# A change to a kernel

A Trainium2 kernel in raw Bass. Each change is traced through the code before it is run; then its result is given, and at the end why.

## The inputs

From the reference program:

~~~python
D_MODEL = 1024
BATCH = 1
SEQ = 512
DEPTH = 1
HEAD_DIM = 64
MIX_WIDTH = D_MODEL
NSA_WIDTH = MIX_WIDTH // 2
DSA_WIDTH = MIX_WIDTH - NSA_WIDTH
NSA_HEADS = NSA_WIDTH // HEAD_DIM
NSA_KV_HEADS = 2
NSA_KV_W = NSA_KV_HEADS * HEAD_DIM
DSA_HEADS = DSA_WIDTH // HEAD_DIM
DSA_KV_HEADS = 2
DSA_KV_W = DSA_KV_HEADS * HEAD_DIM
IDX_HEADS = 4
IDX_DIM = 64
CMP_BLOCK = 32
CMP_STRIDE = 16
CMP_HIDDEN = 256
SEL_BLOCK = 64
SEL_TOPN = 16
WINDOW = 512
DSA_TOPK_MAX = 256
ROPE_THETA = 10000.0
EPS = 1e-6
Q_BLOCK = 128
SEL_Q_BLOCK = 64
NEG = -1e30
FORCE = 1e6
ATTN_SCALE = HEAD_DIM ** -0.5
IN_WIDTHS = (NSA_WIDTH, NSA_KV_W, NSA_KV_W, NSA_KV_W, NSA_KV_W, NSA_KV_W, NSA_KV_W,
             3 * NSA_HEADS, NSA_WIDTH,
             DSA_WIDTH, DSA_KV_W, DSA_KV_W, IDX_HEADS * IDX_DIM, IDX_DIM, IDX_HEADS, DSA_WIDTH)
IN_COLS = sum(IN_WIDTHS)
DEPTH_2 = 2
CTX_LEN = 256
GRID_W = 64
N_MOD = 9
GROUP_W = 256
MIX_W = 4 * GROUP_W
FNET_HEADS = 4
FNET_HD = GROUP_W // FNET_HEADS
def setup_inputs(seed=0):
    out = dict(first_inputs(seed))
    for name, value in second_inputs(seed + 1).items():
        if name != "x":
            out[name + "_2"] = value
    return out
def setup_inputs(seed=0):
    import zlib
    import numpy as np
    out = dict(_drawn_inputs(seed))
    spreads = {}
    factors = {'norm_gain': 8.0,
     'nsa_q_gain': 8.0,
     'nsa_kc_gain': 30.849,
     'nsa_ks_gain': 8.0,
     'nsa_kw_gain': 8.0,
     'cmp_pe_k': 8.0,
     'cmp_k_b1': 29.246,
     'cmp_pe_v': 11.666,
     'cmp_v_b1': 64.0,
     'dsa_q_gain': 8.0,
     'dsa_k_gain': 8.0,
     'ctx_2': 200.0,
     'c_ctx_2': 66.968,
     'g_q_2': 200.0,
     'w_uq_2': 23.048,
     'g_kv_2': 200.0,
     'g_sgu_2': 200.0,
     'b_sgu_2': 200.0,
     's_pool_2': 175.488,
     'g_ffn2_2': 115.296,
     'b_ada_2': 5.333,
     'g_ffn1_2': 8.0,
     'w13_ffn1_2': 5.049,
     'w2_ffn1_2': 5.227,
     'g_mix_2': 19.602,
     'w_fnet_2': 64.0,
     'w_sgu_2': 3.789,
     'w_pool_2': 3.756,
     'w_ukv_2': 8.0}
    for name, (base, spread) in spreads.items():
        noise = np.random.default_rng([zlib.crc32(name.encode()), seed]).standard_normal(out[name].shape)
        drawn = base * np.exp(spread * noise) if base else spread * noise
        out[name] = jnp.asarray(drawn.astype(out[name].dtype))
    for name, factor in factors.items():
        out[name] = (out[name] * factor).astype(out[name].dtype)
    return out
~~~

## The kernel

This version passes the check below. Parts that the changes do not touch are left out, as marked.

~~~python
from contextlib import ExitStack, contextmanager
from itertools import count
import concourse.bass as bass
from concourse import mybir
P = 128
SERIAL = count()
F32 = mybir.dt.float32
F32R = mybir.dt.float32r
ALU = mybir.AluOpType
ACT = mybir.ActivationFunctionType
AX_X = mybir.AxisListType.X
D = 1024
KT = D // P
SEQ = 512
QT = SEQ // P
# ... lines 16 to 58 left out
TOK = SEQ + CTX
# ... lines 60 to 64 left out
GW = 256
MH = 4
QK_NOPE, QK_ROPE, V_HD = 64, 32, 64
QKW = QK_NOPE + QK_ROPE
Q_RANK, KV_RANK = 192, 128
# ... lines 70 to 76 left out
SPANS = [(0, SEQ), (SEQ, TOK)]
RING_W = 2048
class Tally:
    def __init__(self, sem, n=0):
        self.sem, self.n = sem, n
class Chain:
    def __init__(self, tally):
        self.t = tally
        self.eng = None
    def on(self, eng):
        self.eng = eng
        return self
    def mark(self, ins):
        ins.then_inc(self.t.sem, 1)
        self.t.n += 1
        return self.t.n
    def wait(self, n):
        self.eng.wait_ge(self.t.sem, n)
    def link(self, ins):
        self.wait(self.mark(ins))
class Core:
    def __init__(self, nc, ctx):
        self.nc, self.ctx = nc, ctx
        self.sems = {}
    def sb(self, name, shape, dt=F32):
        return self.ctx.enter_context(self.nc.sbuf_tensor(name, shape, dt))
    def tally(self, name):
        if name not in self.sems:
            self.sems[name] = Tally(self.ctx.enter_context(self.nc.semaphore(name)))
        return self.sems[name]
    def keep_warm(self, n, bank):
        for _ in range(n):
            self.nc.tensor.matmul(self.PS[:, bank, 0:P], self.ident[:], self.ident[:], start=True, stop=True)
@contextmanager
def scope(nc):
    with ExitStack() as st:
        yield lambda name, shape, dt=F32: st.enter_context(nc.sbuf_tensor(f"{name}_{next(SERIAL)}", shape, dt))
class Ring:
    def __init__(self, c, sb=None):
# ... lines 116 to 123 left out
        self.rounded = c.tally("w_rounded").sem
# ... lines 125 to 128 left out
        self.ahead = False
# ... lines 130 to 146 left out
        at = slice(m * RING_W // 2, (m + 1) * RING_W // 2)
# ... lines 148 to 189 left out
    c.PS = c.ctx.enter_context(nc.psum_tensor("PS", [P, 8, 512], F32))
    c.dve = Chain(c.tally("dve_step"))
    c.act = Chain(c.tally("act_step"))
    c.step = 0
# ... lines 194 to 196 left out
        def _(sp):
            sp.dma_start(c.ident[:], dram["identity"]).then_inc(const_in.sem, 16)
            sp.wait_ge(const_in.sem, 16)
        @block.vector
        def _(dve):
            nc.vector.memset(c.ones[:], 1.0 / D).then_inc(c.tally("w_split").sem, 2)
            nc.vector.memset(c.ones1[:], 1.0).then_inc(c.tally("w_used").sem, 2)
            nc.vector.memset(c.eps[:], EPS).then_inc(c.tally("psum_drained").sem, 2)
class Operand:
    def __init__(self, c, sb, n, tag, made=False):
        self.c, self.n = c, n
        self.hi, self.lo = sb(f"x_hi_{tag}", [P, KT, n], F32R), sb(f"x_lo_{tag}", [P, KT, n], F32R)
        self.ready = c.tally("x_ready")
        self.r0 = self.ready.n
        self.made = made
# ... lines 212 to 214 left out
        first, self.made = not self.made, True
        return first
    def wait(self, pe, k):
        pe.wait_ge(self.ready.sem, self.r0 + k + 1)
# ... lines 219 to 228 left out
        self.spans, self.gains, self.shifts = spans, gains, shifts
        self.sq, self.normed = normed, normed
# ... lines 231 to 279 left out
    def __init__(self, c, room, n_tok=TOK):
        self.nc, self.hT = c.nc, c.hT[:, :, 0:n_tok]
        self.total, self.sq = room[:, 0, 0:n_tok], room[:, 1:3, 0:n_tok]
        self.squared, self.added = c.tally("n_squared"), c.tally("n_added")
        self.b = {t: t.n for t in (self.squared, self.added)}
        self.squared.n += KT
        self.added.n += KT - 1
# ... lines 287 to 298 left out
    def __init__(self, c, sb, total, inv, banks, n_tok=TOK):
# ... lines 300 to 302 left out
        flat = c.PS[:].rearrange("p b n -> p (b n)")
        self.wide = flat[:, banks[2] * 512:banks[2] * 512 + n_tok]
        self.summed, self.rooted, self.spread, self.kept = (c.tally(n) for n in ("n_summed", "n_rooted", "v_spread", "v_kept"))
# ... lines 306 to 310 left out
        c, b, bank = self.c, self.b, self.banks
# ... lines 312 to 321 left out
    def scalar(self, act, meanwhile):
        c, b = self.c, self.b
        c.nc.scalar.activation(self.warm[:], c.eps[:], ACT.Sqrt)
        act.wait_ge(self.summed.sem, b[self.summed] + 1)
        c.nc.scalar.activation(self.roots[:], c.PS[:, self.banks[0], 0:2 * self.tt:2], ACT.Sqrt, bias=c.eps[:]).then_inc(self.rooted.sem, 1)
        meanwhile()
# ... lines 328 to 341 left out
    def __init__(self, c, sb, x, n, tag):
        super().__init__(c, sb, n, tag)
        self.x = x
        self.rounded = c.tally("x_rounded")
        self.b0 = self.rounded.n
        self.rounded.n += KT
    def wait_hi(self, pe, k):
        pe.wait_ge(self.rounded.sem, self.b0 + k + 1)
    def scalar(self, act, meanwhile):
        for k in range(KT):
            self.c.nc.scalar.activation(self.hi[:, k], self.x[:, k], ACT.Copy).then_inc(self.rounded.sem, 1)
            if k == 1:
                meanwhile()
# ... lines 355 to 361 left out
def opening(x, pe, products_of, finish, parts=(None,)):
# ... lines 363 to 398 left out
def project_rows(c, ring, x, w, col0, n_cols, tiles, out, after=None, beside=None, share=None):
    nc = c.nc
    hi, lo = x.hi, x.lo
# ... lines 402 to 406 left out
    for t0 in range(0, len(tiles), 4):
# ... lines 408 to 508 left out
    ring.ahead = after is not None
# ... lines 510 to 524 left out
    gain_in, squared, rooted, scaled, turned, rounded, split = (
        c.tally("lf_" + n).sem for n in ("gain_in", "squared", "rooted", "scaled", "turned", "rounded", "split"))
    with scope(nc) as sb:
        room = c.hT.rearrange("p k n -> p (k n)")
        rows, gain, sq = room[:, 0:QT * D].rearrange("p (t n) -> p t n", t=QT), room[:, QT * D:QT * D + D], room[:, QT * D + D:QT * D + 2 * D]
        ss, inv = sb("x_ss", [P, QT]), sb("x_inv", [P, QT])
        with nc.Block() as block:
            @block.sync
            def _(sp):
                for t in range(QT):
                    sp.dma_start(rows[:, t, :], dram["x"][t * P:(t + 1) * P, :]).then_inc(loaded[t], 16)
                    if t == 0:
                        sp.dma_start(gain, dram["norm_gain"]).then_inc(gain_in, 16)
                ring.load_ahead(sp, c.step, after)
# ... lines 539 to 588 left out
    ring.ahead = True
class TopK:
    ROUNDS = [(t, r) for t in range(1, QT) for r in range(TOPK // 8)]
    def __init__(self, c, scores, at, top):
        self.c, self.scores, self.at, self.top = c, scores, at, top
        self.done = 0
# ... lines 595 to 604 left out
def project_first(c, sb, ring, x, T, Q, KK, KL, Vx, rows, w1k, pe_t, tri, wi, topk, dram, share):
    nc = c.nc
    hi, lo = x.hi, x.lo
# ... lines 608 to 613 left out
    normed = [n for n in rotated if COL_TILES[n][0] in GAINED]
    tab_in, squared, summed, rooted, inverted, spread = (c.tally("fp_" + n).sem for n in ("tab_in", "squared", "summed", "rooted", "inverted", "spread"))
# ... lines 616 to 619 left out
    turned, stacked, split_done, key_ones = (c.tally("fp_" + n).sem for n in ("turned", "stacked", "split_done", "key_ones"))
    room = c.hT.rearrange("p k n -> p (k n)")
    X = room[:, 0:3 * SEQ].rearrange("p (q n) -> p q n", q=3)
    XS, A, sq = (room[:, i * SEQ:(i + 2) * SEQ].rearrange("p (q n) -> p q n", q=2) for i in (3, 5, 7))
    scored, relu, added, weighted = (c.tally("ix_" + n).sem for n in ("scored", "relu", "added", "weighted"))
    items = [(t, h) for t in range(1, QT) for h in range(IDX_HEADS)]
    R = [rows[:, m % 4, ROFF["z_n"] + SEQ // 2:ROFF["z_n"] + SEQ] if m < 4 else rows[:, m % 4, ROFF["z_d"]:ROFF["z_d"] + SEQ]
         for m in range(len(items))]
    cos, sin = sb("rot_cos", [P, SEQ]), sb("rot_sin", [P, SEQ])
# ... lines 629 to 910 left out
    ring.ahead = False
def compress(c, rows, T, KKc, KLc, Vc, topk, pe_t, tabs, w1k, gates, dram, share):
    nc = c.nc
# ... lines 914 to 920 stand in the diff
    with scope(nc) as sb:
        w1v = sb("cmp_w1", [P, NJ, CMP_HIDDEN])
# ... lines 923 to 926 left out
        cos, sin = sb("cmp_cos", [CMP_PAD, HD]), sb("cmp_sin", [CMP_PAD, HD])
        room = c.hT.rearrange("p k n -> p (k n)")
        S = room[:, 0:4 * SEQ].rearrange("p (i g n) -> p i g n", i=2, g=GROUPS)
        G = room[:, 4 * SEQ:8 * SEQ].rearrange("p (i j g c) -> p i j g c", i=2, j=NJ, g=GROUPS)
# ... lines 931 to 934 left out
        kraw, sq, A, B = (sb("cmp_" + x, [CMP_PAD, GROUPS, HD]) for x in ("kraw", "sq", "a", "b"))
        ss, rt, inv = (sb("cmp_" + x, [CMP_PAD, GROUPS]) for x in ("ss", "rt", "inv"))
        with nc.Block() as block:
            @block.sync
            def _(sp):
                for i, x in enumerate("kv"):
                    sp.dma_start(b1[:, i], dram[f"cmp_{x}_b1"]).then_inc(small_in, 16)
# ... lines 942 to 1029 left out
            def _(pool):
                nc.gpsimd.memset(G[:, :, :, :, N_CMP:CMP_PAD], 0.0).then_inc(zeroed, 1)
                pool.wait_ge(zeroed, 1)
                nc.gpsimd.memset(KLc[HD:HD + 4].bitcast(F32), 1.0).then_inc(zeroed, 1)
                pool.wait_ge(zeroed, 2)
                nc.gpsimd.memset(Vc[:], 1.0).then_inc(zeroed, 1)
            @block.vector
            def _(dve):
# ... lines 1038 to 1066 left out
                for a in range(2):
                    lo, hi = a * 32, a * 32 + 32
# ... lines 1069 to 1073 left out
                last.then_inc(normed, 1)
# ... lines 1075 to 1078 left out
                dve.wait_ge(kmoved, 1)
                ch.link(nc.vector.tensor_tensor(KLc[0:HD].rearrange("p g c -> p (g c)"), c.PS[0:HD, 4, 0:GROUPS * CMP_PAD],
                                                KKc[0:HD].rearrange("p g c -> p (g c)").bitcast(F32), ALU.subtract))
# ... lines 1082 to 1087 stand in the diff
        self.tiles = 1 if branch == "cmp" else t + 1
        self.keys = CMP_PAD if branch == "cmp" else (t + 1) * P
        self.head0 = HEAD_AT["q_d"] if branch == "dsa" else HEAD_AT["q_n"]
# ... lines 1091 to 1094 left out
def attend_first(c, sb, rows, O, Q, KK, KL, KKc, KLc, Vx, Vc, topk, tri, tabs, gates, dram, share):
    nc = c.nc
    order = [(t, b) for t in (3, 2, 0, 1) for b in (("cmp", "sel", "win", "dsa") if t == 0 else ("cmp", "sel", "win"))]
    units = [FirstUnit(t, b) for t, b in order + [(t, "dsa") for t in range(1, QT)]]
    n_units = len(units)
    rounds_at = [2, 4, 5, 1, 5, 5, 0, 0, 0, 0, 0, 1]
# ... lines 1101 to 1108 stand in the diff
    Mx = sb("row_max", [P, 3, GROUPS, 68])
    E = sb("exp_t", [P, 3, 512])
    OT = sb("o_turned", [66, GROUPS, 512])
# ... lines 1112 to 1114 left out
    chosen_mask = sb("chosen", [P, 9 * P], F32R)
    co, tmp = sb("co", [P, 2, HEADS]), sb("o_tmp", [P, 2, HEADS, HD])
# ... lines 1117 to 1120 left out
    items = [(i, g, kt) for i, u in enumerate(units) for g in range(GROUPS) for kt in range(u.tiles)]
    def wait_bank(pe, n):
        if n >= 2:
            pe.wait_ge(maxed, n - 1)
# ... lines 1125 to 1129 left out
    with nc.Block() as block:
        @block.sync
        def _(sp):
            ring = Ring(c)
            ring.load_ahead(sp, c.step, cols_step(ring, dram["w_out"], ALL_TILES))
            for i in range(n_units):
                share.load(sp, i)
        @block.tensor
        def _(pe):
# ... lines 1139 to 1168 left out
            def score(n):
                i, g, kt = items[n]
# ... lines 1171 to 1174 left out
                k_hi, k_lo = (KKc[:, g, keys], KLc[0:68, g, keys]) if u.branch == "cmp" else (KK[:, u.kv + g, keys], KL[0:68, u.kv + g, keys])
# ... lines 1176 to 1325 left out
        def _(dve):
# ... lines 1327 to 1351 left out
            def finish(i):
# ... lines 1353 to 1378 left out
            for i in range(n_units):
                k = units[i + 3].row_items if i + 3 < n_units else 0
                ahead = 2 * k // (first[i + 1] - first[i])
# ... lines 1382 to 1392 left out
                    maxes(i + 3, left, after)
                else:
                    for m in mine:
# ... lines 1396 to 1408 stand in the diff
    b = {t: t.n for t in (scored, masked, expd, turned, weighed, drained)}
# ... lines 1410 to 1417 stand in the diff
    first = [0]
    for u in units:
# ... lines 1420 to 1422 left out
    def s_ps(i, lo, hi):
        return c.PS[:].rearrange("p b n -> p (b n)")[:, s_banks[i % 2] * 512 + lo:s_banks[i % 2] * 512 + hi]
# ... lines 1425 to 1430 stand in the diff
        @block.tensor
        def _(pe):
            def score(i):
                u = units[i]
                if i >= 2:
# ... lines 1436 to 1442 stand in the diff
                pe.wait_ge(expd.sem, b[expd] + i + 1)
                if p >= NPT:
                    pe.wait_ge(moved[(p - NPT) % 2].sem, bm[(p - NPT) % 2] + (p - NPT) // 2 + 1)
# ... lines 1446 to 1448 left out
                last.then_inc(turned.sem, 1)
            def weigh(p):
                i, a, n = pieces[p]
                u = units[i]
                pe.wait_ge(moved[p % 2].sem, bm[p % 2] + p // 2 + 1)
                n_out = len(out_banks)
                if u.group >= n_out and (i == 0 or units[i - 1].group != u.group) and a == 0:
                    pe.wait_ge(drained.sem, b[drained] + u.group - n_out + 1)
                bank = out_banks[u.group % n_out]
# ... lines 1458 to 1461 left out
                last.then_inc(weighed.sem, 1)
# ... lines 1463 to 1547 left out
def project_cols(c, ring, x, w, tiles, spans, drain, after=None, wide=None, refill=None, share=None, warm=0, sums=None):
    nc = c.nc
    hi, lo = x.hi, x.lo
# ... lines 1551 to 1567 left out
    def squares(act, i):
        for d in (2 * i, 2 * i + 1):
            if d == len(tiles) - 2:
                act.wait_ge(half.sem, half0 + 2)
            else:
                act.wait_ge(ring.drained, s0 + i + 3)
            sums.square(act, d)
# ... lines 1575 to 1709 left out
    ring.ahead = after is not None
    ring.due = ring.ahead and sums is not None
def turn_rows(c, tiles, n_tok_tiles, out, ring=None, refill=None, share=None):
    nc = c.nc
    turned, rounded, split = c.tally("tr_turned"), c.tally("tr_rounded"), c.tally("tr_split")
    b = {t: t.n for t in (turned, rounded, split)}
    items = [(j, a, min(a + 4, n_tok_tiles)) for j in range(len(tiles)) for a in range(0, n_tok_tiles, 4)]
    with nc.Block() as block:
        @block.sync
        def _(sp):
            if refill:
                for i in range(2):
                    refill.load(sp, i)
            if share:
                share.load_conditions(sp)
                share.load(sp, 0)
# ... lines 1726 to 1775 left out
        self.at = 0
# ... lines 1777 to 1781 left out
    def __init__(self, ada, s, bufs, product, shares, finish, earlier=None):
# ... lines 1783 to 1819 left out
    def finish(self, dve, ch, some=None):
# ... lines 1821 to 1827 left out
        at = lambda l, v, m: ada.c.mod[:, l, v, m * KT:(m + 1) * KT]
# ... lines 1829 to 1838 left out
def first_block(c, dram):
    nc = c.nc
    O = c.hT.rearrange("p k n -> p (k n)")[:, 0:QT * D].rearrange("p (t n) -> p t n", t=QT)
    with scope(nc) as sb1:
        rows = sb1("first_rows", [P, QT, ROW_COLS])
# ... lines 1844 to 1849 left out
        room = c.hT.rearrange("p k n -> p (k n)")[:, 9 * SEQ:]
        tri, wi = room[:, 9 * P:10 * P], room[:, 10 * P:10 * P + QT * IDX_HEADS].rearrange("p (t h) -> p t h", t=QT)
        at = 10 * P + QT * IDX_HEADS
        topk = TopK(c, room[:, 0:9 * P], {1: 0, 2: 2 * P, 3: 5 * P}, room[:, at:at + 8])
        pe_t = room[:, at + 8:at + 8 + CMP_BLOCK].rearrange("p (i j) -> p i j", i=2)
        Q, KK, KL = sb1("Q", [P, N_ROT, SEQ], F32R), sb1("KK", [P, N_KEYS, SEQ], F32R), sb1("KL", [P, N_KEYS, SEQ], F32R)
# ... lines 1856 to 1874 left out
    def __init__(self, c, sb, dram):
        self.c = c
        self.rows = sb("refill", [P, 2, TT, 2 * P])
        self.src = [dram["x"].rearrange("(t p) n -> p t n", p=P), dram["ctx"].rearrange("(t p) n -> p t n", p=P)]
        self.loaded = [c.tally(f"rf_loaded{i}").sem for i in range(2)]
        self.turned, self.moved = c.tally("rf_turned").sem, c.tally("rf_moved").sem
# ... lines 1881 to 1909 left out
    def wait(self, dve, i):
        dve.wait_ge(self.moved, 3 * i + 3)
# ... lines 1912 to 1916 left out
        hi, lo = x.hi, x.lo
        refill = Refill(c, sb, dram)
        s_c, room = sb("ada_s", [P, 2, D]), sb("ada_room", [P, 3, D])
        share = AdaShare(c.ada, s_c, [room[:, i] for i in range(2)], room[:, 2], [1, 1, 1, 0], [(0, 0), (0, 1), (0, 2)])
        room = sb("first_squares", [P, 3, TOK])
# ... lines 1922 to 1941 left out
        self.items = []
# ... lines 1943 to 1946 left out
        self.at = {}
# ... lines 1948 to 1952 left out
        self.before = {}
# ... lines 1954 to 1968 left out
def ffn_seven(c, sb, ring, total, sums, w13, w2, gains, shifts, gates, spans, tag, after, spots, finish):
# ... lines 1970 to 1973 left out
    items, at = o.items, o.at
# ... lines 1975 to 1980 left out
        room = plain("plain_" + tag, [P, 2 * t_size + hid_size])
# ... lines 1982 to 1984 left out
    share = None
    if spots:
        product = sb("ada_product", [P, D])
        share = AdaShare(c.ada, sb("ada_s", [P, 2, D]), [sb("ada_w", [P, D])[:]], product[:], [1] * len(spots), finish)
# ... lines 1989 to 2002 left out
    flat = c.PS[:].rearrange("p b n -> p (b n)")
# ... lines 2004 to 2007 left out
    q_sum, q_hi, q_ready, q_used = c.tally("v_q_sum"), c.tally("v_q_hi"), c.tally("v_q_ready"), c.tally("v_q_used")
    snapped, posted, made = c.tally("v_snapped"), c.tally("v_posted"), c.tally("f_made")
# ... lines 2010 to 2020 left out
        bank = (2 + 2 * d) % 8 ^ (4 * turn)
# ... lines 2022 to 2059 left out
    with nc.Block() as block:
# ... lines 2061 to 2314 left out
        def _(dve):
# ... lines 2316 to 2385 left out
            def combine(j):
# ... lines 2387 to 2390 left out
                first = ch.mark(nc.vector.tensor_tensor(tt[:, 0], b12, b11, ALU.subtract))
# ... lines 2392 to 2485 left out
    ring.ahead = ring.due = after is not None
# ... lines 2487 to 2489 left out
class Loads:
    def __init__(self, c, name, pairs):
        self.t, self.pairs = c.tally(name), pairs
        self.t.n += 16 * len(pairs)
        self.n = self.t.n
    def issue(self, sp):
        for dst, src in self.pairs:
            sp.dma_start(dst, src).then_inc(self.t.sem, 16)
    def wait(self, eng):
        eng.wait_ge(self.t.sem, self.n)
# ... lines 2500 to 2503 left out
def mix_layer(c, ring, l, total, sums, dram, after, shares, finish, early):
    nc = c.nc
    last = l == LAYERS - 1
    spans = SPANS[:1] if last else SPANS
    n_out = spans[-1][1]
    n_tt = n_out // P
    mod = lambda v, m: c.mod[:, l, v, m * KT:(m + 1) * KT]
    with scope(nc) as sbm:
# ... lines 2512 to 2520 stand in the diff
            latent = Latent(c, l, sbo("latent_w", [P, Latent.SIZE]) if last else flat[:, 4 * TOK:4 * TOK + Latent.SIZE], dram)
            dft_head = sbo("dft_head", [P, 2 * P])
            head_in = Loads(c, "ft_head_in", [(dft_head[:], dram["dft_head"])])
            with scope(nc) as sbx:
                sq = mixf.rearrange("p k n -> p (k n)")[:, 0:4 * TOK].rearrange("p (k n) -> p k n", k=4)
# ... lines 2526 to 2547 left out
                project_cols(c, ring, x, w, kv + REST_TILES, SPANS, drain_in, rows_step(ring, w, OFF_G, 2 * GW),
                             len(kv) if last else None, share=share)
                project_rows(c, ring, x, w, OFF_G, 2 * GW, list(range(n_tt)), rows, cols_step(ring, dram["w_out_2"][l], ALL_TILES),
                             RankNorms(c, sbx, x, cqT, ckvT, spans, dram["g_q"][l], dram["g_kv"][l], [latent.loads, head_in]), share=rest)
# ... lines 2552 to 2559 stand in the diff
                mixing_tail(c, ring, ft, pl, gt, att, *back)
        x = Split(c, sbm, mixf, n_out, f"mix{l}")
# ... lines 2562 to 2569 left out
class Latent:
    SIZE = 4 * MH * QKW + 2 * MH * 64 + 2 * SEQ
    def __init__(self, c, l, room, dram):
# ... lines 2573 to 2581 left out
class RankNorms:
    def __init__(self, c, sb, x, cqT, ckvT, spans, g_q, g_kv, ahead):
# ... lines 2584 to 2593 left out
    def squares(self, act):
        for rows, y, spans, rank, gain, sq, inv, banks in self.jobs:
            n = spans[-1][1]
            self.c.nc.scalar.activation(sq[:, :, 0:n], y[:, :, 0:n], ACT.Square).then_inc(self.squared.sem, 1)
    def roots(self, act):
        act.wait_ge(self.summed.sem, self.b[self.summed] + 2)
        for rows, y, spans, rank, gain, sq, inv, banks in self.jobs:
# ... lines 2601 to 2603 left out
            last.then_inc(self.rooted.sem, 1)
    def tensor(self, pe, i):
        if i > 0:
            return
        for m, (rows, y, spans, rank, gain, sq, inv, banks) in enumerate(self.jobs):
            pe.wait_ge(self.squared.sem, self.b[self.squared] + m + 1)
# ... lines 2610 to 2613 left out
            last.then_inc(self.summed.sem, 1)
    def vector(self, dve, ch, i, n_steps):
        for m, (rows, y, spans, rank, gain, sq, inv, banks) in enumerate(self.jobs):
# ... lines 2617 to 2619 left out
            self.loads.wait(dve)
            dve.wait_ge(self.rooted.sem, self.b[self.rooted] + m + 1)
            ch.link(self.c.nc.vector.reciprocal(inv[:, 0:n], inv[:, 0:n]))
            for j in range(y.shape[1]):
# ... lines 2624 to 2637 stand in the diff
                items.append(("q", h, n, a, e))
                if n == 0:
                    items.append(("qs", h, n, a, e))
            for n, (a, e) in enumerate(SPANS):
                items.append(("k", h, n, a, e))
        for t in range(TT):
# ... lines 2644 to 2715 stand in the diff
        def finish(ch, g, rs, drained):
            ch.link(nc.vector.reciprocal(co[:], rs[:, MH * g:MH * (g + 1)]))
# ... lines 2718 to 2729 stand in the diff
        self.items = [(j, a, min(a + 4, n_tt)) for j in range(2) for a in range(0, n_tt, 4)]
        self.turned, self.moved = c.tally("tr_turned"), c.tally("tr_split")
        self.b = {t: t.n for t in (self.turned, self.moved)}
        for t in self.b:
            t.n += len(self.items)
    def tensor(self, rows, bank):
        for n, (j, a, e) in enumerate(self.items):
# ... lines 2737 to 2739 left out
            last.then_inc(self.turned.sem, 1)
    def scalar(self, act, bank):
        for n, (j, a, e) in enumerate(self.items):
            act.wait_ge(self.turned.sem, self.b[self.turned] + n + 1)
            self.c.nc.scalar.activation(self.out(j)[:, a * P:e * P], self.c.PS[:, bank + n, 0:(e - a) * P], ACT.Copy
                                        ).then_inc(self.moved.sem, 1)
    def wait_moved(self, pe):
        pe.wait_ge(self.moved.sem, self.b[self.moved] + len(self.items))
class Fourier:
    def __init__(self, c, sb, l, spans, fT, mixf, dram, head, head_in, seq):
# ... lines 2750 to 2772 left out
    def sequence(self, pe, i):
# ... lines 2774 to 2776 left out
        step = SEQ // (e - a)
        k0, k1 = a // P, e // P
# ... lines 2779 to 2789 left out
    def scalar(self, act, i):
        j, n = self.seq_items[i]
        a, e = self.spans[n]
        act.wait_ge(self.seq.sem, self.b[self.seq] + i + 1)
        self.c.nc.scalar.activation(self.F[:, j, a:e], self.c.PS[:, 4 + i, 0:e - a], ACT.Copy, scale=((e - a) * 64) ** -0.5
                                    ).then_inc(self.out.sem, 1)
# ... lines 2796 to 2804 left out
class Pooling:
# ... lines 2806 to 2817 left out
    def vector_sums(self, dve, ch):
        nc = self.c.nc
        Z, R = self.Z, self.S[0]
# ... lines 2821 to 2853 left out
        def _(sp):
            pl.loads.issue(sp)
# ... lines 2856 to 2872 left out
        def _(act):
            att_back.scalar(act, 4)
            ft.scalar(act, 0)
            gated_back.scalar(act, 0)
            for i in range(1, n_seq):
                ft.scalar(act, i)
                if i == 1:
                    ring.round(act, c.step + 1, (c.step + 1) // 2, (c.step + 1) % 2, RING_W)
        @block.vector
        def _(dve):
            ft.vector_heads(dve)
            gt.vector_out(dve, gated)
            pl.vector_sums(dve, c.dve.on(dve))
            ring.rest(dve, c.step + 1, (c.step + 1) // 2, (c.step + 1) % 2, RING_W)
            ft.vector_out(dve)
            pl.vector_out(dve)
    ring.second = True
class Gating:
    def __init__(self, c, n_tt, rows, mixf):
        self.c, self.n_tt, self.rows, self.mixf = c, n_tt, rows, mixf
        names = ("gelu", "squared", "rooted", "mixed", "summed", "gated")
        self.gelu, self.squared, self.rooted, self.mixed, self.summed, self.gated = (c.tally("sg_" + x) for x in names)
        counts = ((self.gelu, 1), (self.squared, 1), (self.rooted, 1), (self.mixed, n_tt), (self.summed, 1), (self.gated, n_tt))
# ... lines 2896 to 2903 stand in the diff
        self.gain_in = Loads(self.c, "sg_gain_in", [(self.gain[:], g)])
# ... lines 2905 to 2922 stand in the diff
            return
        if t == 0:
            self.gain_in.wait(nc.vector)
# ... lines 2926 to 2930 left out
    def tensor(self, pe, ft):
        nc, c, b = self.c.nc, self.c, self.b
        self.loads.wait(pe)
# ... lines 2934 to 2953 left out
def finish_output(c, dram, out):
    nc = c.nc
    g_in, stored, turned, rooted, scaled = (c.tally("o_" + x).sem for x in ("gain_in", "stored", "turned", "rooted", "scaled"))
    items = [(t, half) for t in range(QT) for half in range(2)]
    with scope(nc) as sb:
        gain = sb("g_final", [P, D])
        sq = sb("o_sq", [P, D])
        ss, inv, warm = sb("o_ss", [P, QT]), sb("o_inv", [P, QT]), sb("o_warm", [P, 1])
# ... lines 2962 to 2964 left out
            def _(pe):
                for n, (t, half) in enumerate(items):
                    for j in range(4):
                        last = nc.tensor.transpose(c.PS[:, n, j * P:(j + 1) * P], c.hT[:, 4 * half + j, t * P:(t + 1) * P], c.ident[:])
                    last.then_inc(turned, 1)
            @block.scalar
            def _(act):
                ch = c.act.on(act)
                nc.scalar.activation(warm[:], c.eps[:], ACT.Sqrt)
                for t in range(QT):
                    act.wait_ge(turned, 2 * t + 2)
                    ch.link(nc.scalar.activation(sq[:], c.PS[:, 2 * t:2 * t + 2, :].rearrange("p b n -> p (b n)"), ACT.Square, accum_out=ss[:, t:t + 1]))
                    nc.scalar.activation(ss[:, t:t + 1], ss[:, t:t + 1], ACT.Sqrt, bias=c.eps[:], scale=1.0 / D).then_inc(rooted, 1)
# ... lines 2978 to 2989 left out
            def _(sp):
                sp.dma_start(gain[:], dram["g_final"]).then_inc(g_in, 16)
                for n, (t, half) in enumerate(items):
                    at = slice(half * 512, half * 512 + 512)
                    sp.wait_ge(scaled, n + 1)
                    sp.dma_start(out[t * P:(t + 1) * P, at], rows[:, t, at]).then_inc(stored, 16)
                sp.wait_ge(stored, 16 * len(items))
# ... lines 2997 to 3148 left out
~~~

## The check

Each version is built for the chip and then run in the instruction-level simulator with its race detector on. The run must end, and the outputs must be finite and agree with the reference within bounds. A version can fail by a data race, a semaphore race, a deadlock, NaN or inf, wrong values, a read of memory that it has not written, or a refusal by the build. The simulator fills memory that was never written with NaN and refuses most reads of bytes that still belong to an earlier tile. The race detector takes semaphore waits and drains, with what follows from them, as order. Queue order serves between TensorE's matmuls and transposes, except in the row-tile case below; on another engine it does not order a compute instruction's write after an earlier compute instruction's read, whatever the distance. It also counts as data races, when nothing orders them, two engines on one PSUM bank and 32-partition quadrant, reads included; two matmuls from different row tiles of one tiling mode into one bank and quadrant; and two Pool instructions in which different Q7 cores both read or both write the same 16 partitions, the cores being counted from each operand's start partition. A wait on an engine's compute instruction covers its earlier compute instructions. Most reads of SBUF or PSUM bytes last written under another tensor's name are refused, padding included.

## Change 1, to the kernel above

~~~diff
--- before.py
+++ after.py
@@ -914,7 +914,9 @@
     w1_in, w2_in, small_in, tabs_in, kv_in = (c.tally("cmp_" + n).sem for n in ("w1_in", "w2_in", "small_in", "tabs_in", "wk_in"))
     zeroed, stacked, shifted, gathered = (c.tally("cmp_" + n).sem for n in ("zeroed", "stacked", "shifted", "gathered"))
     hid_done, silu_done, hid_turned, hid_moved, out_done = (c.tally("cmp_" + n).sem for n in ("hid", "silu", "hid_turned", "hid_moved", "out"))
-    squared, rooted, summed, normed, kturned, kmoved = (c.tally("cmp_" + n).sem for n in ("squared", "rooted", "summed", "normed", "kturned", "kmoved"))
+    norm_steps = [c.tally("rn_" + n) for n in ("squared", "rooted", "summed")]
+    squared, rooted, summed = (t.sem for t in norm_steps)
+    normed, kturned, kmoved = (c.tally("cmp_" + n).sem for n in ("normed", "kturned", "kmoved"))
     NJ = CMP_BLOCK // 2
     HT = CMP_HIDDEN // P
     GC = GROUPS * CMP_PAD
@@ -1082,6 +1084,8 @@
                 dve.wait_ge(out_done, 2)
                 ch.link(nc.vector.tensor_scalar(Vc[0:CMP_PAD, :, 0:HD], c.PS[0:CMP_PAD, 5, 0:GROUPS * HD].rearrange("p (g d) -> p g d", g=GROUPS),
                                                 valid[:], None, ALU.mult))
+    for t in norm_steps:
+        t.n += 1
 class FirstUnit:
     def __init__(self, t, branch):
         self.t, self.branch = t, branch
@@ -1101,8 +1105,10 @@
     sc_at = topk.at
     early = topk.done
     last_round = {t: TopK.ROUNDS.index((t, TOPK // 8 - 1)) for t in range(1, QT)}
-    names = ("rowed", "maxed", "turned", "moved", "copied", "spread", "scored", "expd", "weighed", "kept", "backed", "finished", "added", "rounded", "picked")
-    rowed, maxed, turned, moved, copied, spread, scored, expd, weighed, kept, backed, finished, added, rounded, picked = (
+    of_items = [c.tally("at_" + x) for x in ("scored", "expd", "weighed")]
+    scored, expd, weighed = (t.sem for t in of_items)
+    names = ("rowed", "maxed", "turned", "moved", "copied", "spread", "kept", "backed", "finished", "added", "rounded", "picked")
+    rowed, maxed, turned, moved, copied, spread, kept, backed, finished, added, rounded, picked = (
         c.tally("af_" + x).sem for x in names)
     QR = sb("qr", [P, 3, HEADS, P], F32R)
     Rv = sb("row_max_t", [P, 2, GROUPS, P])
@@ -1396,13 +1402,15 @@
                         select(m)
                 share.vector(dve, ch, i)
             finish(n_units - 1)
+    for t in of_items:
+        t.n += len(items)
 class Unit:
     def __init__(self, q, k, v, mask, group, at, scale, needs=0):
         self.q, self.k, self.v, self.mask, self.group, self.at, self.scale = q, k, v, mask, group, at, scale
         self.needs = needs
         self.keys = P * len(v)
         self.pieces = [(a, min(4, len(v) - a)) for a in range(0, len(v), 4)]
-def attend(c, sb, tag, units, s_banks, pt_banks, out_banks, finish, room, between=None, chosen=None, share=None):
+def attend(c, sb, tag, units, s_banks, pt_banks, out_banks, finish, room, between=None, chosen=None, share=None, ahead=None):
     nc = c.nc
     names = ["scored", "masked", "expd", "turned", "weighed", "drained"]
     scored, masked, expd, turned, weighed, drained = (c.tally("at_" + x) for x in names)
@@ -1410,8 +1418,9 @@
     moved = [c.tally("at_moved_even"), c.tally("at_moved_odd")]
     bm = [t.n for t in moved]
     most = max(u.keys for u in units)
-    S = sb("at_s_" + tag, [P, 2, most])
     NPT = len(pt_banks)
+    at_s = 3 * most + NPT * 512
+    S = room[:, at_s:at_s + 2 * most].rearrange("p (i n) -> p i n", i=2) if room.shape[1] >= at_s + 2 * most else sb("at_s_" + tag, [P, 2, most])
     E = room[:, 0:3 * most].rearrange("p (i n) -> p i n", i=3)
     PT = room[:, 3 * most:3 * most + NPT * 512].rearrange("p (i n) -> p i n", i=NPT)
     mx, rs = sb("at_mx_" + tag, [P, len(units)]), sb("at_rs_" + tag, [P, len(units)])
@@ -1425,6 +1434,8 @@
     with nc.Block() as block:
         @block.sync
         def _(sp):
+            if ahead:
+                ahead.issue(sp)
             if share:
                 for i in range(len(units)):
                     share.load(sp, i)
@@ -1436,7 +1447,8 @@
                     pe.wait_ge(masked.sem, b[masked] + i - 1)
                 for lo in range(0, u.keys, 512):
                     hi = min(u.keys, lo + 512)
-                    last = nc.tensor.matmul(s_ps(i, lo, hi), u.q, u.k(lo, hi), start=True, stop=True)
+                    for one, (q, k) in enumerate(((0, 0), (0, 1), (1, 0))):
+                        last = nc.tensor.matmul(s_ps(i, lo, hi), u.q[q], u.k[k][:, lo:hi], start=(one == 0), stop=(one == 2))
                 last.then_inc(scored.sem, 1)
             def turn(p):
                 i, a, n = pieces[p]
@@ -2512,9 +2524,9 @@
         mixf = sbm("mixf", [P, KT, n_out])
         with scope(nc) as sbo:
             fT = sbo("fT", [P, 2, n_out])
-            cqT = sbo("cqT", [96, 2, n_out])
-            ckvT = sbo("ckvT", [KV_RANK, 1, TOK])
-            krT = sbo("krT", [QKW, 2, TOK])
+            tables = sbo("latent_or_dft", [P, 2 * QT * SEQ])
+            cqT, ckvT, krT = (tables[0:n, at:at + k * m].rearrange("p (k n) -> p k n", k=k) for n, at, k, m in (
+                (96, 0, 2, n_out), (KV_RANK, 2 * n_out, 1, TOK), (QKW, 2 * n_out + TOK, 2, TOK)))
             Z = sbo("pool_z", [P, 2, ZL])
             rows = sbo("sgu_rows", [P, TT, 2 * GW])
             flat = mixf.rearrange("p k n -> p (k n)")
@@ -2552,8 +2564,8 @@
             gt = Gating(c, n_tt, rows, mixf)
             gt.mixing_room(sbo, dram["w_sgu_t"][l], dram["b_sgu_t"][l])
             att = sbo("att", [P, n_tt, MH * V_HD])
-            seq = FourierTables(c, sbo, l, dram)
-            attention_mixer(c, l, spans, cqT, ckvT, krT, att, dram, gt, latent, seq, flat)
+            seq = FourierTables(c, sbo, tables, l, dram)
+            attention_mixer(c, l, spans, cqT, ckvT, krT, att, dram, gt, latent, seq, flat, ring.plain[:, :, (c.step + 1) % 2])
             with scope(nc) as sb:
                 ft, pl = Fourier(c, sb, l, spans, fT, mixf, dram, dft_head, head_in, seq), Pooling(c, sb, l, spans, Z, mixf, dram)
                 back = [Turned(c, n_tt, lambda j: mixf[:, 2 + j], "att"), Turned(c, n_tt, lambda j: mixf[:, 4 + j], "sgu")]
@@ -2624,14 +2636,18 @@
                 last = ch.mark(self.c.nc.vector.scalar_tensor_tensor(y[:, j, 0:n], y[:, j, 0:n], gain[:, j:j + 1], inv[:, 0:n],
                                                                      ALU.mult, ALU.mult))
             ch.wait(last)
-def attention_mixer(c, l, spans, cqT, ckvT, krT, att, dram, gt, latent, seq, room):
+def attention_mixer(c, l, spans, cqT, ckvT, krT, att, dram, gt, latent, seq, room, idle):
     nc = c.nc
     n_out = spans[-1][1]
     with scope(nc) as sb:
-        qT, kT = sb("qT", [QKW, MH, n_out]), sb("kT", [QKW, MH, TOK])
+        q_hi, q_lo = sb("q_hi", [QKW, MH, n_out], F32R), sb("q_lo", [QKW, MH, n_out], F32R)
+        k_hi, k_lo = sb("k_hi", [QKW, MH, TOK], F32R), sb("k_lo", [QKW, MH, TOK], F32R)
         V = sb("v2", [P, TT, MH * V_HD])
         made, taken = c.tally("mla_made"), c.tally("mla_taken")
         m0, t0 = made.n, taken.n
+        q_made, q_rounded, q_rest, k_rounded, r_made, r_rounded = (c.tally("mla_" + x) for x in (
+            "q_made", "q_rounded", "q_rest", "k_rounded", "rope_made", "rope_rounded"))
+        b = {t: t.n for t in (q_made, q_rounded, q_rest, k_rounded, r_made, r_rounded)}
         items = []
         for h in range(MH):
             for n, (a, e) in enumerate(spans):
@@ -2644,72 +2660,118 @@
             items.append(("v", 0, t, t * P, (t + 1) * P))
         gt_at = len(items) // 2
         gt.norm_room(sb, dram["g_sgu_rows"][l])
-        with scope(nc) as tmp:
-            w_uq, w_uqs, w_ukv, cosT, sinT, loads = latent.w_uq, latent.w_uqs, latent.w_ukv, latent.cos, latent.sin, latent.loads
-            gt.square_room(tmp)
-            A, B = tmp("mla_a", [QKW, SEQ]), tmp("mla_b", [QKW, SEQ])
-            kr = room[0:QKW, 0:TOK]
-            with nc.Block() as block:
-                @block.sync
-                def _(sp):
-                    for ahead in (gt.gain_in, gt.loads, seq.loads):
-                        ahead.issue(sp)
-                @block.tensor
-                def _(pe):
-                    loads.wait(pe)
-                    for i, (what, h, n, a, e) in enumerate(items):
-                        if i >= 6:
-                            pe.wait_ge(taken.sem, t0 + i - 5)
-                        bank = c.PS[:, i % 6, :]
-                        if what in ("q", "qs"):
-                            wt = w_uq if what == "q" else w_uqs
-                            for j in range(2):
-                                last = nc.tensor.matmul(bank[0:QKW, 0:e - a], wt[:, j, h * QKW:(h + 1) * QKW], cqT[:, j, a:e],
-                                                        start=(j == 0), stop=(j == 1))
-                        elif what == "k":
-                            last = nc.tensor.matmul(bank[0:QK_NOPE, 0:e - a], w_ukv[:, h, 0, :], ckvT[:, 0, a:e], start=True, stop=True)
-                        else:
-                            last = nc.tensor.matmul(bank[:, 0:MH * V_HD], ckvT[:, 0, a:e], w_ukv[:, :, 1, :], start=True, stop=True)
-                        last.then_inc(made.sem, 1)
-                    c.keep_warm(5, 6)
-                @block.scalar
-                def _(act):
-                    gt.scalar(act)
-                @block.vector
-                def _(dve):
-                    ch = c.dve.on(dve)
-                    rope = slice(QK_NOPE, QKW)
-                    loads.wait(dve)
-                    ch.mark(nc.vector.tensor_tensor(A[rope], krT[rope, 0, 0:SEQ], cosT[rope], ALU.mult))
-                    ch.mark(nc.vector.tensor_copy(kr[rope, SEQ:TOK], krT[rope, 0, SEQ:TOK]))
-                    ch.link(nc.vector.tensor_tensor(B[rope], krT[rope, 1, 0:SEQ], sinT[rope], ALU.mult))
-                    ch.link(nc.vector.tensor_tensor(kr[rope, 0:SEQ], A[rope], B[rope], ALU.add))
-                    for i, (what, h, n, a, e) in enumerate(items):
-                        bank = c.PS[:, i % 6, :]
-                        dve.wait_ge(made.sem, m0 + i + 1)
-                        if what == "q" and n == 0:
-                            nc.vector.tensor_tensor(A[:], bank[0:QKW, 0:SEQ], cosT[:], ALU.mult).then_inc(taken.sem, 1)
-                            dve.wait_ge(taken.sem, t0 + i + 1)
-                        elif what == "qs":
-                            nc.vector.tensor_tensor(B[:], bank[0:QKW, 0:SEQ], sinT[:], ALU.mult).then_inc(taken.sem, 1)
-                            dve.wait_ge(taken.sem, t0 + i + 1)
-                            ch.link(nc.vector.tensor_tensor(qT[:, h, 0:SEQ], A[:], B[:], ALU.add))
-                        elif what == "q":
-                            nc.vector.tensor_copy(qT[:, h, a:e], bank[0:QKW, 0:e - a]).then_inc(taken.sem, 1)
-                        elif what == "k":
-                            nc.vector.tensor_copy(kT[0:QK_NOPE, h, a:e], bank[0:QK_NOPE, 0:e - a]).then_inc(taken.sem, 1)
-                            nc.vector.tensor_copy(kT[rope, h, a:e], kr[rope, a:e])
-                        else:
-                            nc.vector.tensor_copy(V[:, n, :], bank[:, 0:MH * V_HD]).then_inc(taken.sem, 1)
-                        if i == gt_at:
-                            gt.vector_sums(dve)
+        w_uq, w_uqs, w_ukv, cosT, sinT, loads = latent.w_uq, latent.w_uqs, latent.w_ukv, latent.cos, latent.sin, latent.loads
+        at_sq = TOK + n_out // P * GW
+        gt.square_room(room[:, TOK:at_sq])
+        A, B = (idle[0:QKW, 0, i * SEQ:(i + 1) * SEQ] for i in range(2))
+        qf = idle[0:QKW, 1, 0:2 * n_out].rearrange("p (i n) -> p i n", i=2)
+        rope = slice(QK_NOPE, QKW)
+        kr = room[0:QKW, 0:TOK]
+        with nc.Block() as block:
+            @block.sync
+            def _(sp):
+                for ahead in (gt.gain_in, gt.loads):
+                    ahead.issue(sp)
+            @block.tensor
+            def _(pe):
+                loads.wait(pe)
+                for i, (what, h, n, a, e) in enumerate(items):
+                    if i >= 6:
+                        pe.wait_ge(taken.sem, t0 + i - 5)
+                    bank = c.PS[:, i % 6, :]
+                    if what in ("q", "qs"):
+                        wt = w_uq if what == "q" else w_uqs
+                        for j in range(2):
+                            last = nc.tensor.matmul(bank[0:QKW, 0:e - a], wt[:, j, h * QKW:(h + 1) * QKW], cqT[:, j, a:e],
+                                                    start=(j == 0), stop=(j == 1))
+                    elif what == "k":
+                        last = nc.tensor.matmul(bank[0:QK_NOPE, 0:e - a], w_ukv[:, h, 0, :], ckvT[:, 0, a:e], start=True, stop=True)
+                    else:
+                        last = nc.tensor.matmul(bank[:, 0:MH * V_HD], ckvT[:, 0, a:e], w_ukv[:, :, 1, :], start=True, stop=True)
+                    last.then_inc(made.sem, 1)
+                c.keep_warm(5, 6)
+            @block.scalar
+            def _(act):
+                def round_k(h):
+                    for i, (what, at, n, a, e) in enumerate(items):
+                        if what == "k" and at == h:
+                            act.wait_ge(made.sem, m0 + i + 1)
+                            nc.scalar.activation(k_hi[0:QK_NOPE, h, a:e], c.PS[0:QK_NOPE, i % 6, 0:e - a], ACT.Copy
+                                                 ).then_inc(k_rounded.sem, 1)
+                def round_q(h):
+                    act.wait_ge(q_made.sem, b[q_made] + h + 1)
+                    if len(spans) > 1:
+                        act.wait_ge(taken.sem, t0 + max(i for i, x in enumerate(items) if x[0:2] == ("q", h)) + 1)
+                    nc.scalar.activation(q_hi[:, h, :], qf[:, h % 2, :], ACT.Copy).then_inc(q_rounded.sem, 1)
+                round_k(0)
+                round_q(0)
+                gt.gelus(act)
+                round_k(1)
+                round_q(1)
+                gt.squares(act)
+                round_k(2)
+                act.wait_ge(r_made.sem, b[r_made] + 1)
+                nc.scalar.activation(k_hi[rope], kr[rope, None, :].to_broadcast([QK_ROPE, MH, TOK]), ACT.Copy).then_inc(r_rounded.sem, 1)
+                round_q(2)
+                round_k(3)
+                round_q(3)
+                gt.root(act)
+            @block.gpsimd
+            def _(pool):
+                for h in range(MH):
+                    pool.wait_ge(q_rounded.sem, b[q_rounded] + h + 1)
+                    nc.gpsimd.tensor_tensor(q_lo[:, h, :], qf[:, h % 2, :], q_hi[:, h, :].bitcast(F32), ALU.subtract).then_inc(q_rest.sem, 1)
+                    if h == 1:
+                        pool.wait_ge(q_rest.sem, b[q_rest] + h + 1)
+                        pool.wait_ge(r_rounded.sem, b[r_rounded] + 1)
+                        nc.gpsimd.tensor_tensor(k_lo[rope], kr[rope, None, :].to_broadcast([QK_ROPE, MH, TOK]), k_hi[rope].bitcast(F32),
+                                                ALU.subtract).then_inc(r_rounded.sem, 1)
+                        pool.wait_ge(r_rounded.sem, b[r_rounded] + 2)
+            @block.vector
+            def _(dve):
+                ch = c.dve.on(dve)
+                loads.wait(dve)
+                ch.mark(nc.vector.tensor_tensor(A[rope], krT[rope, 0, 0:SEQ], cosT[rope], ALU.mult))
+                ch.mark(nc.vector.tensor_copy(kr[rope, SEQ:TOK], krT[rope, 0, SEQ:TOK]))
+                ch.link(nc.vector.tensor_tensor(B[rope], krT[rope, 1, 0:SEQ], sinT[rope], ALU.mult))
+                nc.vector.tensor_tensor(kr[rope, 0:SEQ], A[rope], B[rope], ALU.add).then_inc(r_made.sem, 1)
+                dve.wait_ge(r_made.sem, b[r_made] + 1)
+                k_done = 0
+                for i, (what, h, n, a, e) in enumerate(items):
+                    bank = c.PS[:, i % 6, :]
+                    dve.wait_ge(made.sem, m0 + i + 1)
+                    if what == "q" and n == 0:
+                        if h > 0:
+                            dve.wait_ge(q_made.sem, b[q_made] + h)
+                        nc.vector.tensor_tensor(A[:], bank[0:QKW, 0:SEQ], cosT[:], ALU.mult).then_inc(taken.sem, 1)
+                        dve.wait_ge(taken.sem, t0 + i + 1)
+                    elif what == "qs":
+                        nc.vector.tensor_tensor(B[:], bank[0:QKW, 0:SEQ], sinT[:], ALU.mult).then_inc(taken.sem, 1)
+                        dve.wait_ge(taken.sem, t0 + i + 1)
+                        if h >= 2:
+                            dve.wait_ge(q_rest.sem, b[q_rest] + h - 1)
+                        nc.vector.tensor_tensor(qf[:, h % 2, 0:SEQ], A[:], B[:], ALU.add).then_inc(q_made.sem, 1)
+                    elif what == "q":
+                        nc.vector.tensor_copy(qf[:, h % 2, a:e], bank[0:QKW, 0:e - a]).then_inc(taken.sem, 1)
+                    elif what == "k":
+                        k_done += 1
+                        dve.wait_ge(k_rounded.sem, b[k_rounded] + k_done)
+                        nc.vector.tensor_tensor(k_lo[0:QK_NOPE, h, a:e], bank[0:QK_NOPE, 0:e - a], k_hi[0:QK_NOPE, h, a:e].bitcast(F32),
+                                                ALU.subtract).then_inc(taken.sem, 1)
+                    else:
+                        nc.vector.tensor_copy(V[:, n, :], bank[:, 0:MH * V_HD]).then_inc(taken.sem, 1)
+                    if i == gt_at:
+                        gt.vector_sums(dve)
         made.n += len(items)
         taken.n += len(items)
+        for t, d in ((q_made, MH), (q_rounded, MH), (q_rest, MH), (k_rounded, MH * len(SPANS)), (r_made, 1), (r_rounded, 2)):
+            t.n += d
         units, groups = [], []
         for t in range(n_out // P):
             kt = list(range(TT)) if t < QT else list(range(QT, TT))
             for h in range(MH):
-                units.append(Unit(qT[:, h, t * P:(t + 1) * P], lambda lo, hi, h=h, k0=kt[0] * P: kT[:, h, k0 + lo:k0 + hi],
+                q, k0 = slice(t * P, (t + 1) * P), kt[0] * P
+                units.append(Unit((q_hi[:, h, q], q_lo[:, h, q]), (k_hi[:, h, k0:], k_lo[:, h, k0:]),
                                   [V[:, x, h * V_HD:min(h + 2, MH) * V_HD] for x in kt], None, len(groups), h * V_HD, QKW ** -0.5))
             groups.append(t)
         co = sb("mla_co", [P, MH])
@@ -2718,12 +2780,12 @@
             nc.vector.tensor_tensor(att[:, g, :].rearrange("p (h d) -> p h d", h=MH),
                                     c.PS[:, 7, 0:MH * V_HD].rearrange("p (h d) -> p h d", h=MH),
                                     co[:, :, None].to_broadcast([P, MH, V_HD]), ALU.mult).then_inc(drained.sem, 1)
-        attend(c, sb, f"m{l}", units, [0, 2], [4, 5, 6], [7], finish, room, gt.between)
+        attend(c, sb, f"m{l}", units, [0, 2], [4, 5, 6], [7], finish, room, gt.between, ahead=seq.loads)
 class FourierTables:
-    def __init__(self, c, sb, l, dram):
-        self.CL, self.SL = sb("dft_cos", [P, QT, SEQ]), sb("dft_nsin", [P, QT, SEQ])
+    def __init__(self, c, sb, room, l, dram):
+        self.CL, self.SL = (room[:, i * QT * SEQ:(i + 1) * QT * SEQ].rearrange("p (t n) -> p t n", t=QT) for i in range(2))
         self.wf = sb("w_fnet", [P, 2, P])
-        self.loads = Loads(c, "ft_seq_in", [(self.CL[:], dram["dft_cos"]), (self.SL[:], dram["dft_nsin"]), (self.wf[:], dram["w_fnet"][l])])
+        self.loads = Loads(c, "ft_seq_in", [(self.CL, dram["dft_cos"]), (self.SL, dram["dft_nsin"]), (self.wf[:], dram["w_fnet"][l])])
 class Turned:
     def __init__(self, c, n_tt, out, tag):
         self.c, self.out, self.tag = c, out, tag
@@ -2896,8 +2958,8 @@
         self.b = {t: t.n for t, _ in counts}
         for t, d in counts:
             t.n += d
-    def square_room(self, sb):
-        self.sq = sb("sgu_sq", [P, self.n_tt, GW])
+    def square_room(self, room):
+        self.sq = room.rearrange("p (t n) -> p t n", t=self.n_tt)
     def norm_room(self, sb, g):
         self.gain = sb("sgu_gain", [P, MH, 64])
         self.ss = sb("sgu_ss", [P, self.n_tt * MH])
@@ -2905,18 +2967,20 @@
     def mixing_room(self, sb, w_t, b_t):
         self.wsT, self.bs = sb("w_sgu", [P, MH, P]), sb("b_sgu", [P, MH])
         self.loads = Loads(self.c, "sg_in", [(self.wsT[:], w_t), (self.bs[:], b_t)])
-    def scalar(self, act):
+    def gelus(self, act):
+        G = self.rows[:, 0:self.n_tt]
+        self.c.nc.scalar.activation(G, G, ACT.Gelu_apprx_tanh).then_inc(self.gelu.sem, 1)
+    def squares(self, act):
+        act.wait_ge(self.gelu.sem, self.b[self.gelu] + 1)
+        self.c.nc.scalar.activation(self.sq, self.rows[:, 0:self.n_tt, GW:2 * GW], ACT.Square).then_inc(self.squared.sem, 1)
+    def root(self, act):
         nc, b = self.c.nc, self.b
-        G = self.rows[:, 0:self.n_tt]
-        nc.scalar.activation(G, G, ACT.Gelu_apprx_tanh).then_inc(self.gelu.sem, 1)
-        act.wait_ge(self.gelu.sem, b[self.gelu] + 1)
-        nc.scalar.activation(self.sq[:], G[:, :, GW:2 * GW], ACT.Square).then_inc(self.squared.sem, 1)
         act.wait_ge(self.summed.sem, b[self.summed] + 1)
         nc.scalar.activation(self.ss[:], self.ss[:], ACT.Sqrt, bias=self.c.eps[:], scale=1.0 / 64).then_inc(self.rooted.sem, 1)
     def vector_sums(self, dve):
         nc, b = self.c.nc, self.b
         dve.wait_ge(self.squared.sem, b[self.squared] + 1)
-        nc.vector.reduce_sum(self.ss[:], self.sq[:].rearrange("p t (h d) -> p (t h) d", h=MH), AX_X).then_inc(self.summed.sem, 1)
+        nc.vector.reduce_sum(self.ss[:], self.sq.rearrange("p t (h d) -> p (t h) d", h=MH), AX_X).then_inc(self.summed.sem, 1)
     def between(self, ch, t):
         nc = self.c.nc
         if t >= self.n_tt:
~~~

### Trace

**Step 1. Hunks in order.**
- `compress`: semaphores squared, rooted and summed become tallies `rn_*`, each advanced by 1 at the end.
- `attend_first`: scored, expd and weighed become `at_*`, each advanced by `len(items)`.
- `attend`: `S` moves into `room` where it fits; `ahead.issue(sp)` is added; each score piece takes three matmuls.
- `mix_layer`: cqT, ckvT and krT become views of `latent_or_dft`, which also holds the DFT tables; `ring.plain[:, :, (c.step + 1) % 2]` is passed as scratch.
- `attention_mixer`: q and k become hi/lo F32R pairs, ScalarE rounds, Pool and VectorE subtract, and six `mla_*` tallies are added.
- `FourierTables`, `Gating`: tables and squares are views; `scalar` is split in three.

**Step 2. Do the merged semaphores keep their bases?** Six names go and six come, so the count is level. `RankNorms` and `attend` wait at `self.b[...]` or `b[...]` plus an index, taken from `t.n`. `compress` and `attend_first` use raw counts, and they belong to the first part, where the tallies start at 0. The increments of `squared`, `weighed` and the rest stand in lines left out; the added 1 and `len(items)` cannot be checked there. `wait_bank` waits on `maxed`, which is not one of the renamed semaphores.

**Step 3. `tables` layout.** Width is 2·4·512 = 4096. Layer 0 (`n_out` 768): cqT 0–1536, ckvT 1536–2304, krT 2304–3840. Layer 1 (512): 0–1024, 1024–1792, 1792–3328. No overlap. Could the DFT loads land on live latents? The loads leave the projection block, where they used to be issued, and go out at `if ahead: ahead.issue(sp)` in the next block. cqT and ckvT are read only by TensorE in the projection block, krT only by VectorE there. The block change separates them. CL takes 0–2048 and SL 2048–4096, both fully written by DMA under the same tensor name.

**Step 4. `room` layout.** `flat` has 8·768 = 6144 columns in layer 0. Latent starts at 4·768 = 3072 with size 1536+512+1024 = 3072, ending at 6144. `kr` takes 0–768, `square_room` 768–2304. Clear of latent. In layer 1 the flat is 4096, the squares end at 1792, and latent has its own tile.
In `attend`, `most` = 768 and `at_s` = 2304+1536 = 3840; S ends at 5376 ≤ 6144, so layer 0 uses the room, on top of latent weights that nobody reads any more. Layer 1 has 5376 > 4096 and falls back to `sb`.

**Step 5. Space.** In layer 0 the q/k pairs grow from 24576 to 49152 bytes. The tables save 31744 − 16384 = 15360; the temporaries A, B and squares (10240) and S (6144) leave. The projection part is 1024 bytes lower. Attention is above its old self, yet at +9216 over the old common base, below the old projection peak of +10240 apart from small statistics. Layer 1's sum of the changed and layer-dependent tiles, leaving out `latent_or_dft`, which is equal in both, and small statistics, is 83968 and stays under layer 0's 86016. The earlier `project_cols` phase grows by 1024 or 3072; its total cannot be formed.

**Step 6. The scratch `idle`.** Is that ring slot free? The load code is left out. What is printed: `mixing_tail` rounds `c.step + 1` with the same `(c.step + 1) % 2`, so that step uses this slot. Whether its load is issued in the tail or before is in an unseen line, as is the width that must hold `0:2 * n_out`, 1536. The printed lines show no load before the tail.

**Step 7. Projection order, layer 0.** Each head has q, qs, q, k, k; items 0–19, then v 20–25; `gt_at` = 13, the first k of head 2.
Head 0: TensorE runs items 0–5 freely. VectorE item 0 writes A, waits `taken`; item 1 writes B, waits, adds into `qf[0]` and marks `q_made`; item 2 copies the rest. Item 3 waits `k_rounded` ≥ 1. ScalarE's `round_k(0)` needs only made 4 and 5, so it proceeds. `round_q(0)` waits `q_made` 1 and `taken` 3, which covers the copied columns.
Middle: VectorE item 13 waits `k_rounded` ≥ 5, the first increment of `round_k(2)`. Before it ScalarE needs `round_q(1)`, `taken` ≥ 8, already given, and `squares`, which depends only on `gelus`. Then `vector_sums` finds `squared` met. No cycle.
Last: `round_q(3)` needs item 17 taken. VectorE's head 3 waits `q_rest` ≥ 2, issued by Pool before its rope wait. `root` waits `summed` from item 13. Closed.

**Step 8. Layer 1.** Four items per head, `gt_at` = 11, the second k of head 2, waiting `k_rounded` ≥ 6 from `round_k(2)`. The single span means the `qs` add completes qf, so `q_made` alone suffices. The final increment of 8 for `k_rounded` equals 4 heads by 2 spans.

**Step 9. Overwrites.** Rewriting qf slot 0 for head 2 waits `q_rest` ≥ 1; Pool had waited `q_rounded`, so ScalarE's read is done too. Rewriting A waits `q_made` ≥ h, which also covers B. The opening add is awaited through `r_made`, and its earlier copy into `kr` is covered by that wait.

**Step 10. PSUM.** A k bank is read by ScalarE, then by VectorE after `k_rounded`, then rewritten by TensorE after `taken`. Never two engines at once. `keep_warm` uses bank 6, outside `i % 6`. This matters because the Trainium skill's PSUM page makes even two reads of one bank and quadrant a collision.

**Step 11. Pool cores.** q_lo starts at partition 0, so cores 4 and 5 hold 64–95; the rope op starts at 64, so cores 0 and 1 hold them. The GPSIMD page says consecutive Pool instructions do not order the cores. Before the rope op stands `pool.wait_ge(q_rest.sem, b[q_rest] + h + 1)`, after it `pool.wait_ge(r_rounded.sem, b[r_rounded] + 2)`. Both sides are held. `k_hi[rope]` is awaited through `r_rounded` 1. Pool's operands are all SBUF.

**Step 12. Scores.** All four operands are F32R written as F32R over all 96 partitions: 0–63 per head, 64–95 by the broadcast ops. The three matmuls open with `start=(one == 0)` and finish before the next bank piece, so no second group clears the bits. For t ≥ 4, `k0` = 512 and 256 keys remain, which fits. The two-register split drops only lo·lo.

**Step 13. Weighing.** Every printed wait closes. The riskiest new access is the Pool rope subtraction, closed by the `q_rest` and `r_rounded` waits around it. What remains is the unseen ring load, the unseen counts of the renamed semaphores and the projection-phase space; none shows a fault. The forecast is a pass.

Verdict before the run: it passes the check (chance of passing: 77 in 100).

### Result

The version passed the check. It also gave the right result on a Trainium2 chip.

## Why change 1 passed

A near version failed with a data race:

~~~text
RaceCondition: Serialization hazard (Pool instruction with Q7 core 4 reading SBUF partitions 64-79 then Pool instruction with Q7 core 0 reading SBUF partitions 64-79): the earlier instruction is Pool instruction #102 and engine Pool is only synchronized with Pool instructions through #100 when the current instruction issues; two Q7 cores both reading, or both writing, the same 16 SBUF partitions at the same time can corrupt data and hang the Pool engine (seen on trn2 hardware). Make the Pool engine wait for the earlier instruction's completion before it issues the current one.
Earlier instruction:
[cut]
~~~

From that version to this one:

~~~diff
--- before.py
+++ after.py
@@ -2723,7 +2723,9 @@
                     nc.gpsimd.tensor_tensor(q_lo[:, h, :], qf[:, h % 2, :], q_hi[:, h, :].bitcast(F32), ALU.subtract).then_inc(q_rest.sem, 1)
                     if h == 1:
+                        pool.wait_ge(q_rest.sem, b[q_rest] + h + 1)
                         pool.wait_ge(r_rounded.sem, b[r_rounded] + 1)
                         nc.gpsimd.tensor_tensor(k_lo[rope], kr[rope, None, :].to_broadcast([QK_ROPE, MH, TOK]), k_hi[rope].bitcast(F32),
-                                                ALU.subtract)
+                                                ALU.subtract).then_inc(r_rounded.sem, 1)
+                        pool.wait_ge(r_rounded.sem, b[r_rounded] + 2)
             @block.vector
             def _(dve):
@@ -2763,5 +2765,5 @@
         made.n += len(items)
         taken.n += len(items)
-        for t, d in ((q_made, MH), (q_rounded, MH), (q_rest, MH), (k_rounded, MH * len(SPANS)), (r_made, 1), (r_rounded, 1)):
+        for t, d in ((q_made, MH), (q_rounded, MH), (q_rest, MH), (k_rounded, MH * len(SPANS)), (r_made, 1), (r_rounded, 2)):
             t.n += d
         units, groups = [], []
~~~

The place most easily broken is Pool's rope subtraction. Its operands start at partition 64 (`kr[rope...]`, `k_hi[rope]`), while the q_lo subtraction starts at partition 0. With cores counted from each operand's start, cores 4 and 5 serve 64–95 in one and cores 0 and 1 in the other.

The near version waited there only on `r_rounded`, an increment by ScalarE after its k rounding. That says nothing about Pool's own q_lo instruction for h = 1. The message says so: core 4 then core 0 read 64–79, with Pool synchronized through #100 and the earlier instruction being #102. That pair is likely q_lo at h = 1 and then the rope subtraction.

The passing version puts `pool.wait_ge(q_rest.sem, b[q_rest] + h + 1)` before it. The wait `pool.wait_ge(r_rounded.sem, b[r_rounded] + 2)` guards the reverse pair, rope and then q_lo at h = 2; the message does not show that pair, and no run of a version lacking only that wait is shown. The advance of `r_rounded` from 1 to 2 keeps the second layer's base right.

The deciding rule is in the message and the check: two Q7 cores must not both read or both write the same 16 partitions unordered. The message reports the hazard as seen on trn2 hardware.

The trace in hindsight. The forecast was right. Step 11 decided it: it counted the cores from each operand's start and named both waits that order the two Pool instructions.

No step's conclusion proved false. One detail of step 12 is loose: the split into partitions 0–63 and 64–95 holds for `k_hi` and `k_lo` alone, since `q_hi` and `q_lo` are written over all 96 partitions in one instruction per head.

Step 2 rested on left-out increments in `compress` and `attend_first`; step 6 on the unseen ring load and the shape of `ring.plain`; step 5 on a projection-phase total that could not be formed. For this version the pass settles all three in the check: the space sufficed, the scratch slot raised no hazard, and the renamed semaphores met their waits. The run on the chip also gave the right result.

To carry over. When a change adds Pool compute instructions whose operands start at different partitions but cover the same ones, count the Q7 cores from each start and look for a wait on Pool's own completion between each such pair, in both directions.
